# A change to a kernel

A Trainium2 kernel in Tile. Each change is traced through the code before it is run; then its result is given, and at the end why.

## The inputs

From the reference program:

~~~python
D_MODEL = 2048
BATCH = 1
SEQ = 512
DEPTH = 1
CHUNK = 64
N_MIXERS = 4
N_CONV_LAYERS = len(range(0, DEPTH, N_MIXERS))
N_POOL_LAYERS = len(range(1, DEPTH, N_MIXERS))
N_ATT_LAYERS = len(range(2, DEPTH, N_MIXERS))
N_SSM_LAYERS = len(range(3, DEPTH, N_MIXERS))
D_FF = 4 * D_MODEL
CONV_WIDTH = 3
POOL_WINDOWS = (2, 4, 8, 16)
N_POOL_GROUPS = len(POOL_WINDOWS)
POOL_GROUP = D_MODEL // N_POOL_GROUPS
ATT_HEAD_DIM = 128
ATT_HEADS = D_MODEL // ATT_HEAD_DIM
ATT_LEFT_CHUNKS = 8
ATT_PAD = ATT_LEFT_CHUNKS * CHUNK
ATT_BAND = ATT_PAD + CHUNK
REL_CLIP = 256
MASK_VALUE = -1e30
SSM_GROUP = 16
SSM_GROUPS = D_MODEL // SSM_GROUP
SSM_STATE = 64
SSM_BLOCK = 16
SSM_N_BLOCKS = SSM_GROUPS // SSM_BLOCK
DT_MIN = 1e-3
DT_MAX = 1e-1
RMS_EPS = 1e-6
kernel_name = 'interleaved_hybrid_streaming_encoder'
_drawn_inputs = setup_inputs
def setup_inputs(seed: int = 0) -> dict:
    key = jax.random.key(seed)
    ks = jax.random.split(key, 32)
    f32 = jnp.float32
    def nrm(k, shape, scale):
        return jax.random.normal(k, shape, f32) * scale
    nA, nB, nC, nD = N_CONV_LAYERS, N_POOL_LAYERS, N_ATT_LAYERS, N_SSM_LAYERS
    G, N = SSM_GROUPS, SSM_STATE
    inv_d = D_MODEL ** -0.5
    return {
        'x': nrm(ks[0], (BATCH, SEQ, D_MODEL), 1.0),
        'norm_mix': 1.0 + nrm(ks[1], (DEPTH, D_MODEL), 0.02),
        'norm_mlp': 1.0 + nrm(ks[2], (DEPTH, D_MODEL), 0.02),
        'mlp_w1': nrm(ks[3], (DEPTH, D_MODEL, D_FF), inv_d),
        'mlp_w2': nrm(ks[4], (DEPTH, D_FF, D_MODEL), D_FF ** -0.5),
        'conv_w_in': nrm(ks[5], (nA, D_MODEL, 3 * D_MODEL), inv_d),
        'conv_w': nrm(ks[6], (nA, CONV_WIDTH, D_MODEL), CONV_WIDTH ** -0.5),
        'conv_w_out': nrm(ks[7], (nA, D_MODEL, D_MODEL), inv_d),
        'pool_w_in': nrm(ks[8], (nB, D_MODEL, D_MODEL), inv_d),
        'pool_w_group': nrm(ks[9], (nB, N_POOL_GROUPS, POOL_GROUP, POOL_GROUP), POOL_GROUP ** -0.5),
        'pool_scale': 1.0 + nrm(ks[10], (nB, D_MODEL), 0.1),
        'att_w_qkv': nrm(ks[11], (nC, D_MODEL, 3 * D_MODEL), inv_d),
        'att_q_norm': 1.0 + nrm(ks[12], (nC, ATT_HEAD_DIM), 0.02),
        'att_k_norm': 1.0 + nrm(ks[13], (nC, ATT_HEAD_DIM), 0.02),
        'att_rel_bias': nrm(ks[14], (nC, ATT_HEADS, 2 * REL_CLIP + 1), 0.5),
        'att_w_out': nrm(ks[15], (nC, D_MODEL, D_MODEL), inv_d),
        'ssm_a_re': -0.5 + nrm(ks[16], (nD, G, N), 0.01),
        'ssm_a_im': math.pi * jnp.arange(N, dtype=f32) + nrm(ks[17], (nD, G, N), 0.01),
        'ssm_log_dt': jax.random.uniform(ks[18], (nD, G), f32, math.log(DT_MIN), math.log(DT_MAX)),
        'ssm_b_re': nrm(ks[19], (nD, G, N, SSM_GROUP), (2 * SSM_GROUP) ** -0.5),
        'ssm_b_im': nrm(ks[20], (nD, G, N, SSM_GROUP), (2 * SSM_GROUP) ** -0.5),
        'ssm_c_re': nrm(ks[21], (nD, G, SSM_GROUP, N), (2 * N) ** -0.5 * 4.0),
        'ssm_c_im': nrm(ks[22], (nD, G, SSM_GROUP, N), (2 * N) ** -0.5 * 4.0),
        'ssm_d': nrm(ks[23], (nD, D_MODEL), 1.0),
        'ssm_w_glu': nrm(ks[24], (nD, D_MODEL, 2 * D_MODEL), inv_d),
    }
def setup_inputs(seed=0):
    import zlib
    import numpy as np
    out = dict(_drawn_inputs(seed))
    spreads = {}
    factors = {'norm_mlp': 3.657}
    for name, (base, spread) in spreads.items():
        noise = np.random.default_rng([zlib.crc32(name.encode()), seed]).standard_normal(out[name].shape)
        drawn = base * np.exp(spread * noise) if base else spread * noise
        out[name] = __import__('jax').numpy.asarray(drawn.astype(out[name].dtype))
    for name, factor in factors.items():
        out[name] = (out[name] * factor).astype(out[name].dtype)
    return out
~~~

## The kernel

This version passes the check below.

~~~python
from contextlib import ExitStack
import concourse.bass as bass
import concourse.tile as tile
from concourse import mybir
from concourse.masks import make_identity
from concourse._compat import with_exitstack
F32 = mybir.dt.float32
F32R = mybir.dt.float32r
AF = mybir.ActivationFunctionType
ALU = mybir.AluOpType
P = 128
D = 2048
S = 512
DFF = 8192
KT = D // P
NP = KT // 2
HS = S // 2
GC = 256
XC = 512
NG = D // GC
NCH = DFF // D
QK = 4
WARM = 22
RING = 3
RMS_EPS = 1e-6
Y11, T1, T2, Y22, T3, Y21, T4 = range(7)
X11, S1, S2, S4, S3, X12, X22 = range(7)
@with_exitstack
def trunk_kernel(
    ctx: ExitStack,
    tc: tile.TileContext,
    x: bass.AP,
    norm_mix: bass.AP,
    norm_mlp: bass.AP,
    mlp_w1: bass.AP,
    mlp_w2: bass.AP,
    conv_w_in: bass.AP,
    conv_w: bass.AP,
    conv_w_out: bass.AP,
    out: bass.AP,
):
    nc = tc.nc
    x, out = x[0], out[0]
    w_in, w_out = conv_w_in[0], conv_w_out[0]
    w1, w2 = mlp_w1[0], mlp_w2[0]
    act, dve, pe = nc.scalar, nc.vector, nc.tensor
    dram = ctx.enter_context(tc.tile_pool(name="dram", bufs=1, space=bass.MemoryType.DRAM))
    cst = ctx.enter_context(tc.tile_pool(name="cst", bufs=1))
    wp = ctx.enter_context(tc.tile_pool(name="wp", bufs=2))
    psum = ctx.enter_context(tc.tile_pool(name="psum", bufs=8, space=bass.MemoryType.PSUM))
    x_res = dram.tile([NG, P, 2 * S], F32, name="x_res")
    x_mid = [dram.tile([NG, P, 2 * S], F32, name=f"x_mid{i}") for i in range(NCH)]
    t_mid = dram.tile([NP, P, 4, HS], F32, name="t_mid")
    hidden = [dram.tile([NP, P, 8, HS], F32, name=f"hidden{i}") for i in range(NCH)]
    cst.tile([P, 224], F32, name="lead")
    ident = cst.tile([P, P], F32, name="ident")
    ones = cst.tile([P, P], F32, name="ones")
    rows = cst.tile([5 * KT, P], F32, name="rows")
    par = cst.tile([P, P], F32, name="par")
    rbc = cst.tile([P, S], F32, name="rbc")
    ssq = cst.tile([P, S], F32, name="ssq")
    def gain(which, kt):
        return par[:, which * KT + kt : which * KT + kt + 1]
    def tap(i, kt):
        return par[:, (2 + i) * KT + kt : (2 + i) * KT + kt + 1]
    def split(hi, lo, src):
        act.copy(hi, src)
        dve.tensor_tensor(out=lo, in0=src, in1=hi.bitcast(F32), op=ALU.subtract)
    def bank():
        return psum.tile([P, S], F32, tag="acc", name="acc")
    def squares(xk, first, pool):
        if first:
            act.activation(ssq, xk, AF.Square)
        else:
            sq = pool.tile([P, S], F32, tag="sq", name="sq")
            act.activation(sq, xk, AF.Square)
            dve.tensor_tensor(out=ssq, in0=ssq, in1=sq, op=ALU.add)
    def token_factors(pool):
        total = bank()
        pe.matmul(total, ones, ssq, start=True, stop=True)
        m = pool.tile([P, S], F32, tag="sq", name="m")
        t = pool.tile([P, S], F32, tag="sq", name="t")
        dve.tensor_scalar(m, total, 1.0 / D, RMS_EPS, op0=ALU.mult, op1=ALU.add)
        act.activation(t, m, AF.Sqrt)
        dve.reciprocal(rbc, t)
        dve.tensor_tensor(out=t, in0=rbc, in1=rbc, op=ALU.mult)
        dve.tensor_tensor(out=t, in0=t, in1=m, op=ALU.mult)
        dve.tensor_scalar(t, t, -0.5, 1.5, op0=ALU.mult, op1=ALU.add)
        dve.tensor_tensor(out=rbc, in0=rbc, in1=t, op=ALU.mult)
    def load(w, r0, c0):
        r = wp.tile([P, KT, GC], F32, tag="r", name="r")
        for k in range(0, KT, QK):
            src = w[r0 + k * P : r0 + (k + QK) * P, c0 : c0 + GC]
            nc.sync.dma_start(r[:, k : k + QK, :], src.rearrange("(k p) c -> p k c", p=P))
        return r
    def operand(src, shape):
        hi = wp.tile(shape, F32R, tag="whi", name="whi", bufs=RING)
        lo = wp.tile(shape, F32R, tag="wlo", name="wlo", bufs=RING)
        split(hi, lo, src)
        return hi, lo
    def unit(acc, r, k0, a_hi, a_lo, k_first=False):
        hi, lo = operand(r[:, k0 : k0 + QK, :], [P, QK, GC])
        js, ks = range(2), range(QK)
        for j, k in [(j, k) for k in ks for j in js] if k_first else [(j, k) for j in js for k in ks]:
            cs = slice(j * P, (j + 1) * P)
            a, b = a_hi[:, k0 + k, :], a_lo[:, k0 + k, :]
            first, last = k0 + k == 0, k0 + k == KT - 1
            pe.matmul(acc[j], hi[:, k, cs], a, start=first, stop=False)
            pe.matmul(acc[j], hi[:, k, cs], b, start=False, stop=False)
            pe.matmul(acc[j], lo[:, k, cs], a, start=False, stop=last)
    def plain(w, c0, a_hi, a_lo):
        acc = [bank() for _ in range(2)]
        r = load(w, 0, c0)
        for k0 in range(0, KT, QK):
            unit(acc, r, k0, a_hi, a_lo)
        return acc
    def quarters(r):
        v = r.rearrange("p (k h) c -> p k h c", h=2)
        x11, x12, x21, x22 = v[:, :, 0, :P], v[:, :, 1, :P], v[:, :, 0, P:], v[:, :, 1, P:]
        shape = [P, NP, P]
        s_a = wp.tile(shape, F32, tag="s", name="s")
        s_b = wp.tile(shape, F32, tag="s", name="s")
        def tt(o, a, b, op=ALU.subtract):
            dve.tensor_tensor(out=o, in0=a, in1=b, op=op)
        tt(s_a, x21, x22, ALU.add)
        yield X11, operand(x11, shape)
        tt(s_b, s_a, x11)
        yield S1, operand(s_a, shape)
        yield S2, operand(s_b, shape)
        tt(s_a, x12, s_b)
        yield S4, operand(s_a, shape)
        tt(x21, x11, x21)
        yield S3, operand(x21, shape)
        yield X12, operand(x12, shape)
        yield X22, operand(x22, shape)
    def fast(r, forms, c):
        bx, by, bz = (bank()[:, :HS] for _ in range(3))
        sums = {X11: bx, S1: bz, S2: bx, S4: bz, S3: bx, X12: by, X22: bx}
        t0, t1 = slice(0, HS), slice(HS, S)
        for i, (hi, lo) in quarters(r):
            acc = sums[i]
            f_hi, f_lo = forms[i]
            for k in range(NP):
                first, last = k == 0 and i in (X11, S1, X12), k == NP - 1
                pe.matmul(acc, hi[:, k, :], f_hi[:, k, :], start=first, stop=False, skip_group_check=True)
                pe.matmul(acc, hi[:, k, :], f_lo[:, k, :], start=False, stop=False, skip_group_check=True)
                pe.matmul(acc, lo[:, k, :], f_hi[:, k, :], start=False, stop=last, skip_group_check=True)
            if i == X11:
                act.copy(c[:, 0, t0], acc)
            elif i == S1:
                act.copy(c[:, 1, t1], acc)
            elif i == S2:
                act.copy(c[:, 0, t1], acc)
            elif i == X22:
                act.copy(c[:, 1, t0], acc)
            else:
                o = {S4: c[:, 0, t1], S3: c[:, 1, t1], X12: c[:, 0, t0]}[i]
                dve.tensor_tensor(out=o, in0=acc, in1=o, op=ALU.add)
    def differences(q):
        for o, a, b in ((4, 1, 0), (5, 3, 4), (6, 3, 1), (7, 2, 5)):
            dve.tensor_tensor(out=q[:, o, :], in0=q[:, a, :], in1=q[:, b, :], op=ALU.subtract)
    PLACE = {Y11: 0, Y21: 2, Y22: 3, T1: 4, T2: 5, T3: 6, T4: 7}
    es_h = ExitStack()
    hp = es_h.enter_context(tc.tile_pool(name="hp", bufs=1))
    h_hi = hp.tile([P, KT, S], F32R, name="h_hi")
    h_lo = hp.tile([P, KT, S], F32R, name="h_lo")
    cw = es_h.enter_context(tc.tile_pool(name="cw", bufs=2))
    dve.memset(ones, 1.0)
    dve.memset(rows, 0.0)
    make_identity(nc, ident)
    act.dma_start(rows[:KT], norm_mix[0].rearrange("(k p) -> k p", p=P))
    act.dma_start(rows[KT : 2 * KT], norm_mlp[0].rearrange("(k p) -> k p", p=P))
    act.dma_start(rows[2 * KT :], conv_w[0].rearrange("t (k p) -> (t k) p", p=P))
    warm = bank()
    for _ in range(WARM):
        pe.matmul(warm[:, :P], ones, ones, start=True, stop=True)
    pc = bank()
    pe.transpose(pc[:, : 5 * KT], rows, ident[: 5 * KT, : 5 * KT])
    dve.tensor_copy(par[:, : 5 * KT], pc[:, : 5 * KT])
    parts = [D, 2 * D, 0]
    acc_n = [[bank() for _ in range(2)] for _ in range(2)]
    r_n = [wp.tile([P, KT, GC], F32, tag="r", name="r") for _ in range(2)]
    XK = XC // P
    with tc.tile_pool(name="xin", bufs=2, side="right", reuse_waits="tile") as xin:
        for c in range(D // XC):
            xn = xin.tile([P, S // P, XC], F32, tag="xn", name="xn")
            for b in range(S // P):
                nc.sync.dma_start(
                    xn[:, b, :], x[b * P : (b + 1) * P, c * XC : (c + 1) * XC]
                )
            for i in range(2):
                src = w_in[c * XC : (c + 1) * XC, parts[i] : parts[i] + GC]
                nc.sync.dma_start(
                    r_n[i][:, c * XK : (c + 1) * XK, :], src.rearrange("(k p) c -> p k c", p=P)
                )
            for j in range(0, XK, 2):
                xs = xin.tile([P, 2, S], F32, tag="xs", name="xs")
                for i in range(2):
                    kt = c * XK + j + i
                    pt = bank()
                    for b in range(S // P):
                        pe.transpose(
                            pt[:, b * P : (b + 1) * P], xn[:, b, (j + i) * P : (j + i + 1) * P], ident
                        )
                    act.activation(h_hi[:, kt, :], pt, AF.Copy, scale=gain(0, kt))
                    dve.scalar_tensor_tensor(
                        out=h_lo[:, kt, :], in0=pt, scalar=gain(0, kt),
                        in1=h_hi[:, kt, :].bitcast(F32), op0=ALU.mult, op1=ALU.subtract,
                    )
                    dve.tensor_copy(xs[:, i, :], pt)
                    squares(xs[:, i, :], kt == 0, cw)
                nc.sync.dma_start(x_res[(c * XK + j) // 2], xs.rearrange("p i t -> p (i t)"))
            for i in range(2):
                unit(acc_n[i], r_n[i], c * XK, h_hi, h_lo, k_first=c == 0)
        token_factors(cw)
    with tc.tile_pool(name="gp", bufs=1, side="right", reuse_waits="tile") as gp:
        g_hi = gp.tile([P, KT, S], F32R, name="g_hi")
        g_lo = gp.tile([P, KT, S], F32R, name="g_lo")
        pad = 16
        for n in range(NG):
            def part(i):
                if n == 0 and i < 2:
                    return acc_n[i]
                return plain(w_in, parts[i] + n * GC, h_hi, h_lo)
            acc_c = part(0)
            us = []
            for j in range(2):
                u = cw.tile([P, pad + S], F32, tag="u", name="u")
                dve.memset(u[:, pad - 2 : pad], 0.0)
                dve.tensor_tensor(out=u[:, pad:], in0=acc_c[j], in1=rbc, op=ALU.mult)
                us.append(u)
            acc_v = part(1)
            cvs = []
            for j in range(2):
                kt, u = n * 2 + j, us[j]
                cv = cw.tile([P, S], F32, tag="cv", name="cv")
                dve.tensor_tensor(out=cv, in0=acc_v[j], in1=rbc, op=ALU.mult)
                dve.tensor_tensor(out=u[:, pad:], in0=u[:, pad:], in1=cv, op=ALU.mult)
                act.activation(cv, u[:, pad - 2 : pad - 2 + S], AF.Copy, scale=tap(0, kt))
                for i in (1, 2):
                    dve.scalar_tensor_tensor(
                        out=cv, in0=u[:, pad - 2 + i : pad - 2 + i + S], scalar=tap(i, kt), in1=cv,
                        op0=ALU.mult, op1=ALU.add,
                    )
                dve.tensor_tensor(out=cv, in0=cv, in1=rbc, op=ALU.mult)
                cvs.append(cv)
            acc_b = part(2)
            for j in range(2):
                kt, cv = n * 2 + j, cvs[j]
                dve.tensor_tensor(out=cv, in0=acc_b[j], in1=cv, op=ALU.mult)
                split(g_hi[:, kt, :], g_lo[:, kt, :], cv)
        es_h.close()
        fa = ctx.enter_context(tc.tile_pool(name="fa", bufs=1, reuse_waits="tile"))
        def form(pool, i):
            return tuple(
                pool.tile([P, NP, HS], F32R, tag=f"f{n}{i}", name=f"f{n}") for n in ("hi", "lo")
            )
        forms = {i: form(fa, i) for i in (Y11, Y21, Y22)}
        with tc.tile_pool(name="ow", bufs=2, reuse_waits="tile") as ow:
            for n in range(NG):
                xt = ow.tile([P, 2, S], F32, tag="xt", name="xt")
                nc.sync.dma_start(xt.rearrange("p i t -> p (i t)"), x_res[n])
                acc = plain(w_out, n * GC, g_hi, g_lo)
                q = ow.tile([P, 8, HS], F32, tag="q", name="q")
                for j in range(2):
                    xk = xt[:, j, :]
                    dve.tensor_tensor(out=xk, in0=acc[j], in1=xk, op=ALU.add)
                    act.activation(
                        q[:, 2 * j : 2 * j + 2, :].rearrange("p h t -> p (h t)"), xk, AF.Copy,
                        scale=gain(1, 2 * n + j),
                    )
                nc.sync.dma_start(x_mid[0][n], xt.rearrange("p i t -> p (i t)"))
                for i in (Y11, Y21, Y22):
                    hi, lo = forms[i]
                    split(hi[:, n, :], lo[:, n, :], q[:, PLACE[i], :])
                differences(q)
                nc.sync.dma_start(t_mid[n], q[:, 4:, :])
                for j in range(2):
                    squares(xt[:, j, :], n + j == 0, ow)
    fb = ctx.enter_context(tc.tile_pool(name="fb", bufs=1, side="right", reuse_waits="tile"))
    home = {i: fa if i in (Y11, Y21, Y22) else fb for i in range(7)}
    def read(i, src, pool):
        f = pool.tile([P, NP, HS], F32, tag="q", name="f")
        nc.sync.dma_start(f, src.rearrange("k p t -> p k t"))
        made = form(home[i], i)
        split(*made, f)
        return made
    with tc.tile_pool(name="mw", bufs=2, reuse_waits="tile") as mw:
        for i, k in ((T1, 0), (T2, 1), (T3, 2), (T4, 3)):
            forms[i] = read(i, t_mid[:, :, k, :], mw)
        token_factors(mw)
        for n in range(DFF // GC):
            c = mw.tile([P, 2, S], F32, tag="c", name="c")
            fast(load(w1, 0, n * GC), forms, c)
            r = rbc.unsqueeze(1).to_broadcast([P, 2, S])
            dve.scalar_tensor_tensor(out=c, in0=c, scalar=0.0, in1=r, op0=ALU.max, op1=ALU.mult)
            q = mw.tile([P, 8, HS], F32, tag="q", name="q")
            act.activation(
                q[:, :4, :].rearrange("p q t -> p (q t)"), c.rearrange("p i t -> p (i t)"), AF.Square
            )
            differences(q)
            nc.sync.dma_start(hidden[n // NP][n % NP], q)
    with tc.tile_pool(name="vw", bufs=2, reuse_waits="tile") as vw:
        def finish(n, c):
            o = vw.tile([P, S // P, GC], F32, tag="o", name="o", bufs=1)
            for b in range(0, S // P, 2):
                pt = bank()
                for i in range(2):
                    for j in range(2):
                        pe.transpose(
                            pt[:, i * GC + j * P : i * GC + (j + 1) * P],
                            c[:, j, (b + i) * P : (b + i + 1) * P], ident,
                        )
                act.copy(o[:, b : b + 2, :].rearrange("p b c -> p (b c)"), pt)
            act.dma_start(out[:, n * GC : (n + 1) * GC].rearrange("(b p) c -> p b c", p=P), o)
        done = None
        for ch in range(NCH):
            for i in range(7):
                forms[i] = read(i, hidden[ch][:, :, PLACE[i], :], vw)
            for n in range(NG):
                xt = vw.tile([P, 2, S], F32, tag="xt", name="xt")
                nc.sync.dma_start(xt.rearrange("p i t -> p (i t)"), x_mid[ch][n])
                c = vw.tile([P, 2, S], F32, tag="c", name="c")
                fast(load(w2, ch * D, n * GC), forms, c)
                dve.tensor_tensor(out=c, in0=c, in1=xt, op=ALU.add)
                if ch < NCH - 1:
                    nc.sync.dma_start(x_mid[ch + 1][n], c.rearrange("p i t -> p (i t)"))
                else:
                    if done:
                        finish(*done)
                    done = n, c
        finish(*done)
_INS = [
    "x", "norm_mix", "norm_mlp", "mlp_w1", "mlp_w2", "conv_w_in", "conv_w", "conv_w_out",
]
_OUTS = [((1, S, D), "float32")]
def kernel(**inputs):
    import numpy as _np
    import concourse.bacc as _bacc
    import concourse.tile as _tile
    from concourse import mybir as _mybir
    from concourse.bass_utils import run_bass_kernel_spmd as _run
    nc = _bacc.Bacc("TRN2", target_bir_lowering=False, num_devices=1, dynamic_dma_scratch_size=1024)
    arrays, args = {}, []
    for name in _INS:
        a = _np.ascontiguousarray(inputs[name])
        arrays[f"in_{name}_dram"] = a
        args.append(nc.dram_tensor(f"in_{name}_dram", a.shape, _mybir.dt.from_np(a.dtype), kind="ExternalInput").ap())
    for i, (shape, dtype) in enumerate(_OUTS):
        dt = _mybir.dt.from_np(_np.dtype(dtype))
        args.append(nc.dram_tensor(f"out_{i}_dram", shape, dt, kind="ExternalOutput").ap())
    with _tile.TileContext(nc) as tc:
        trunk_kernel(tc, *args)
    r = _run(nc, [arrays], core_ids=[0])
    got = tuple(r.results[0][f"out_{i}_dram"] for i in range(len(_OUTS)))
    return got[0]
~~~

## The check

Each version is built for the chip and then run in the instruction-level simulator with its race detector on. The run must end, and the outputs must be finite and agree with the reference within bounds. A version can fail by a data race, a semaphore race, a deadlock, NaN or inf, wrong values, a read of memory that it has not written, or a refusal by the build. The simulator fills memory that was never written with NaN and refuses most reads of bytes that still belong to an earlier tile. Tile gives a tile its slot at its first write; tiles of one tag take their slots in the order in which the code first writes them, while other ready work may be reordered; a deadlock over slots is found when the kernel is built.

## Change 1, to the kernel above

~~~diff
--- before.py
+++ after.py
@@ -22,8 +22,11 @@
 QK = 4
 WARM = 22
 RING = 3
+LEAD = 2
 RMS_EPS = 1e-6
-Y11, T1, T2, Y22, T3, Y21, T4 = range(7)
+Y11, T1, T2, Y22, T3, Y21, T4, Y12 = range(8)
+PLACE = {Y11: 0, Y12: 1, Y21: 2, Y22: 3, T1: 4, T2: 5, T3: 6, T4: 7}
+HOME = {Y11: 0, Y12: 1, T1: 1, Y21: 2, Y22: 3}
 X11, S1, S2, S4, S3, X12, X22 = range(7)
 @with_exitstack
 def trunk_kernel(
@@ -50,15 +53,23 @@
     psum = ctx.enter_context(tc.tile_pool(name="psum", bufs=8, space=bass.MemoryType.PSUM))
     x_res = dram.tile([NG, P, 2 * S], F32, name="x_res")
     x_mid = [dram.tile([NG, P, 2 * S], F32, name=f"x_mid{i}") for i in range(NCH)]
-    t_mid = dram.tile([NP, P, 4, HS], F32, name="t_mid")
+    gated = dram.tile([NP, P, 8, HS], F32, name="gated")
+    normed = dram.tile([NP, P, 8, HS], F32, name="normed")
     hidden = [dram.tile([NP, P, 8, HS], F32, name=f"hidden{i}") for i in range(NCH)]
-    cst.tile([P, 224], F32, name="lead")
     ident = cst.tile([P, P], F32, name="ident")
     ones = cst.tile([P, P], F32, name="ones")
-    rows = cst.tile([5 * KT, P], F32, name="rows")
     par = cst.tile([P, P], F32, name="par")
     rbc = cst.tile([P, S], F32, name="rbc")
     ssq = cst.tile([P, S], F32, name="ssq")
+    cst.tile([P, 80], F32, name="ahead")
+    quart = [cst.tile([P, 4, NP, HS], F32R, name=f"q_{n}") for n in ("hi", "lo")]
+    sums = [cst.tile([P, 2, NP, HS], F32R, name=f"t_{n}") for n in ("hi", "lo")]
+    cst.tile([P, 16], F32, name="behind")
+    last_sum = [cst.tile([P, NP, HS], F32R, name=f"u_{n}") for n in ("hi", "lo")]
+    def form(i):
+        if i == T4:
+            return last_sum
+        return [quart[n][:, HOME[i]] if i in HOME else sums[n][:, i == T3] for n in range(2)]
     def gain(which, kt):
         return par[:, which * KT + kt : which * KT + kt + 1]
     def tap(i, kt):
@@ -68,18 +79,10 @@
         dve.tensor_tensor(out=lo, in0=src, in1=hi.bitcast(F32), op=ALU.subtract)
     def bank():
         return psum.tile([P, S], F32, tag="acc", name="acc")
-    def squares(xk, first, pool):
-        if first:
-            act.activation(ssq, xk, AF.Square)
-        else:
-            sq = pool.tile([P, S], F32, tag="sq", name="sq")
-            act.activation(sq, xk, AF.Square)
-            dve.tensor_tensor(out=ssq, in0=ssq, in1=sq, op=ALU.add)
-    def token_factors(pool):
+    def token_factors(tile):
         total = bank()
         pe.matmul(total, ones, ssq, start=True, stop=True)
-        m = pool.tile([P, S], F32, tag="sq", name="m")
-        t = pool.tile([P, S], F32, tag="sq", name="t")
+        m, t = tile("m"), tile("t")
         dve.tensor_scalar(m, total, 1.0 / D, RMS_EPS, op0=ALU.mult, op1=ALU.add)
         act.activation(t, m, AF.Sqrt)
         dve.reciprocal(rbc, t)
@@ -98,22 +101,17 @@
         lo = wp.tile(shape, F32R, tag="wlo", name="wlo", bufs=RING)
         split(hi, lo, src)
         return hi, lo
-    def unit(acc, r, k0, a_hi, a_lo, k_first=False):
-        hi, lo = operand(r[:, k0 : k0 + QK, :], [P, QK, GC])
+    def plain_operand(r, k0):
+        return operand(r[:, k0 : k0 + QK, :], [P, QK, GC])
+    def plain_products(acc, w, k0, k_first):
+        hi, lo = w
         js, ks = range(2), range(QK)
         for j, k in [(j, k) for k in ks for j in js] if k_first else [(j, k) for j in js for k in ks]:
-            cs = slice(j * P, (j + 1) * P)
-            a, b = a_hi[:, k0 + k, :], a_lo[:, k0 + k, :]
-            first, last = k0 + k == 0, k0 + k == KT - 1
-            pe.matmul(acc[j], hi[:, k, cs], a, start=first, stop=False)
+            cs, kt = slice(j * P, (j + 1) * P), k0 + k
+            a, b = (quart[i][:, kt % 2 * 2 : kt % 2 * 2 + 2, kt // 2, :] for i in range(2))
+            pe.matmul(acc[j], hi[:, k, cs], a, start=kt == 0, stop=False)
             pe.matmul(acc[j], hi[:, k, cs], b, start=False, stop=False)
-            pe.matmul(acc[j], lo[:, k, cs], a, start=False, stop=last)
-    def plain(w, c0, a_hi, a_lo):
-        acc = [bank() for _ in range(2)]
-        r = load(w, 0, c0)
-        for k0 in range(0, KT, QK):
-            unit(acc, r, k0, a_hi, a_lo)
-        return acc
+            pe.matmul(acc[j], lo[:, k, cs], a, start=False, stop=kt == KT - 1)
     def quarters(r):
         v = r.rearrange("p (k h) c -> p k h c", h=2)
         x11, x12, x21, x22 = v[:, :, 0, :P], v[:, :, 1, :P], v[:, :, 0, P:], v[:, :, 1, P:]
@@ -122,66 +120,254 @@
         s_b = wp.tile(shape, F32, tag="s", name="s")
         def tt(o, a, b, op=ALU.subtract):
             dve.tensor_tensor(out=o, in0=a, in1=b, op=op)
-        tt(s_a, x21, x22, ALU.add)
-        yield X11, operand(x11, shape)
-        tt(s_b, s_a, x11)
-        yield S1, operand(s_a, shape)
-        yield S2, operand(s_b, shape)
-        tt(s_a, x12, s_b)
-        yield S4, operand(s_a, shape)
-        tt(x21, x11, x21)
-        yield S3, operand(x21, shape)
-        yield X12, operand(x12, shape)
-        yield X22, operand(x22, shape)
-    def fast(r, forms, c):
-        bx, by, bz = (bank()[:, :HS] for _ in range(3))
-        sums = {X11: bx, S1: bz, S2: bx, S4: bz, S3: bx, X12: by, X22: bx}
+        add = {
+            S1: lambda: tt(s_a, x21, x22, ALU.add),
+            S2: lambda: tt(s_b, s_a, x11),
+            S4: lambda: tt(s_a, x12, s_b),
+            S3: lambda: tt(x21, x11, x21),
+        }
+        src = {X11: x11, S1: s_a, S2: s_b, S4: s_a, S3: x21, X12: x12, X22: x22}
+        return add, {i: lambda t=t: operand(t, shape) for i, t in src.items()}
+    def differences(q):
+        def tt(o, a, b):
+            dve.tensor_tensor(out=q[:, o, :], in0=q[:, a, :], in1=q[:, b, :], op=ALU.subtract)
+        tt(slice(4, 8, 2), slice(1, 4, 2), slice(0, 2))
+        tt(5, 3, 4)
+        tt(7, 2, 5)
+    steps = []
+    between = {}
+    def at(i, fn, *args):
+        between.setdefault(i, []).append((fn, args))
+    loads = []
+    def new_block(w, r0, c0, n):
+        box = {"start": len(steps), "end": len(steps) + n}
+        at(loads[-2]["end"] - LEAD - 1 if len(loads) > 1 else -1, lambda: box.update(r=load(w, r0, c0)))
+        loads.append(box)
+        return box
+    def tile_c(box):
+        box["c"] = mw.tile([P, 2, S], F32, tag="c", name="c")
+        return box["c"]
+    def plain(w, r0, c0):
+        box = new_block(w, r0, c0, KT // QK)
+        def multiply(op, k0):
+            if k0 == 0:
+                box["acc"] = [bank() for _ in range(2)]
+            plain_products(box["acc"], op, k0, k_first=True)
+        def out(k0):
+            if k0 == KT - QK:
+                c = tile_c(box)
+                for j in range(2):
+                    act.copy(c[:, j, :], box["acc"][j])
+        for k0 in range(0, KT, QK):
+            steps.append((
+                lambda: None,
+                lambda k0=k0: plain_operand(box["r"], k0),
+                lambda op, k0=k0: multiply(op, k0),
+                lambda k0=k0: out(k0),
+            ))
+        return box
+    def fast(w, r0, c0, late=False):
+        box = new_block(w, r0, c0, 7)
         t0, t1 = slice(0, HS), slice(HS, S)
-        for i, (hi, lo) in quarters(r):
-            acc = sums[i]
-            f_hi, f_lo = forms[i]
+        def add(i):
+            if "made" not in box:
+                box["made"] = quarters(box["r"])
+            if late and i in (S1, S2):
+                if i == S2:
+                    box["made"][0][S1]()
+                    box["made"][0][S2]()
+            else:
+                box["made"][0].get(i, lambda: None)()
+        def multiply(op, i):
+            if i == X11:
+                bx, by, bz = (bank()[:, :HS] for _ in range(3))
+                box["acc"] = {X11: bx, S1: bz, S2: bx, S4: bz, S3: bx, X12: by, X22: bx}
+            acc = box["acc"][i]
+            hi, lo = op
+            f_hi, f_lo = form(i)
             for k in range(NP):
                 first, last = k == 0 and i in (X11, S1, X12), k == NP - 1
                 pe.matmul(acc, hi[:, k, :], f_hi[:, k, :], start=first, stop=False, skip_group_check=True)
                 pe.matmul(acc, hi[:, k, :], f_lo[:, k, :], start=False, stop=False, skip_group_check=True)
                 pe.matmul(acc, lo[:, k, :], f_hi[:, k, :], start=False, stop=last, skip_group_check=True)
-            if i == X11:
-                act.copy(c[:, 0, t0], acc)
-            elif i == S1:
-                act.copy(c[:, 1, t1], acc)
-            elif i == S2:
-                act.copy(c[:, 0, t1], acc)
-            elif i == X22:
-                act.copy(c[:, 1, t0], acc)
+        def out(i):
+            acc = box["acc"][i]
+            c = tile_c(box) if i == X11 else box["c"]
+            o = {
+                X11: c[:, 0, t0], S1: c[:, 1, t1], S2: c[:, 0, t1], S4: c[:, 0, t1],
+                S3: c[:, 1, t1], X12: c[:, 0, t0], X22: c[:, 1, t0],
+            }[i]
+            if i in (S4, S3, X12):
+                dve.tensor_tensor(out=o, in0=acc, in1=o, op=ALU.add)
             else:
-                o = {S4: c[:, 0, t1], S3: c[:, 1, t1], X12: c[:, 0, t0]}[i]
-                dve.tensor_tensor(out=o, in0=acc, in1=o, op=ALU.add)
-    def differences(q):
-        for o, a, b in ((4, 1, 0), (5, 3, 4), (6, 3, 1), (7, 2, 5)):
-            dve.tensor_tensor(out=q[:, o, :], in0=q[:, a, :], in1=q[:, b, :], op=ALU.subtract)
-    PLACE = {Y11: 0, Y21: 2, Y22: 3, T1: 4, T2: 5, T3: 6, T4: 7}
-    es_h = ExitStack()
-    hp = es_h.enter_context(tc.tile_pool(name="hp", bufs=1))
-    h_hi = hp.tile([P, KT, S], F32R, name="h_hi")
-    h_lo = hp.tile([P, KT, S], F32R, name="h_lo")
-    cw = es_h.enter_context(tc.tile_pool(name="cw", bufs=2))
-    dve.memset(ones, 1.0)
-    dve.memset(rows, 0.0)
-    make_identity(nc, ident)
-    act.dma_start(rows[:KT], norm_mix[0].rearrange("(k p) -> k p", p=P))
-    act.dma_start(rows[KT : 2 * KT], norm_mlp[0].rearrange("(k p) -> k p", p=P))
-    act.dma_start(rows[2 * KT :], conv_w[0].rearrange("t (k p) -> (t k) p", p=P))
-    warm = bank()
-    for _ in range(WARM):
-        pe.matmul(warm[:, :P], ones, ones, start=True, stop=True)
-    pc = bank()
-    pe.transpose(pc[:, : 5 * KT], rows, ident[: 5 * KT, : 5 * KT])
-    dve.tensor_copy(par[:, : 5 * KT], pc[:, : 5 * KT])
+                act.copy(o, acc)
+        for i in (X11, X12, S2, S1, S3, S4, X22) if late else range(7):
+            steps.append((
+                lambda i=i: add(i),
+                lambda i=i: box["made"][1][i](),
+                lambda op, i=i: multiply(op, i),
+                lambda i=i: out(i),
+            ))
+        return box
+    def tile_q(name):
+        return mw.tile([P, 8, HS], F32, tag="q", name=name, bufs=3)
+    def tile_x(name="xt"):
+        return mw.tile([P, 2, 16 + S], F32, tag="xt", name=name)
+    def fetch(box, src, i):
+        box[i] = tile_q("f")
+        nc.sync.dma_start(box[i], src[:, :, PLACE[i], :].rearrange("k p t -> p k t"))
+    def settle(box, i):
+        split(*form(i), box.pop(i))
+    def fetch_pairs(box, src, k, n):
+        box[k] = tile_q("f")
+        for i in range(n):
+            nc.sync.dma_start(box[k][:, 4 * i : 4 * i + 4, :], src[k + i, :, :4, :])
+    def settle_pairs(box, k, n):
+        f = box.pop(k).rearrange("p (k q) t -> p q k t", q=4)[:, :, :n, :]
+        split(*(quart[i][:, :, k : k + n, :] for i in range(2)), f)
+    def settle_last(box):
+        split(*(quart[i][:, :, NP - 1, :] for i in range(2)), box["q"][:, :4, :])
+    def pass_over(last, first, src):
+        s, f, box = last["start"], first["start"], {}
+        at(s - 2, fetch_pairs, box, src, 0, 2)
+        at(s, fetch_pairs, box, src, 2, 2)
+        at(s + 1, settle_pairs, box, 0, 2)
+        at(s + 1, fetch_pairs, box, src, 4, 2)
+        at(s + 2, settle_pairs, box, 2, 2)
+        at(s + 3, settle_pairs, box, 4, 2)
+        at(s + 3, fetch_pairs, box, src, 6, 1)
+        at(f, settle_pairs, box, 6, 1)
+        at(f, settle_last, last)
+        box = {}
+        at(f + 1, fetch, box, src, T2)
+        at(f + 2, fetch, box, src, T3)
+        at(f + 3, settle, box, T2)
+        at(f + 3, fetch, box, src, T1)
+        at(f + 3, settle, box, T3)
+        at(f + 3, fetch, box, src, T4)
+        at(f + 4, settle, box, T1)
+        at(f + 6, settle, box, T4)
+    def exchange(start, src, reads):
+        box = {}
+        for i in range(7):
+            at(start + reads[i], fetch, box, src, i)
+        for i, t in enumerate((2, 3, 4, 6, 9, 10, 11)):
+            at(start + t, settle, box, i)
+    wide = lambda t: t.unsqueeze(1).to_broadcast([P, 2, S])
+    flat = lambda t: t.rearrange("p i t -> p (i t)")
+    def tt(o, a, b, op):
+        dve.tensor_tensor(out=o, in0=a, in1=b, op=op)
+    def keep(box, dst):
+        nc.sync.dma_start(dst, box["q"])
+    def conv(n, box_c, box_v, d):
+        e = box_v["end"]
+        def product():
+            tt(box_v["c"], box_c["c"], box_v["c"], ALU.mult)
+        def factor():
+            u = box_v["u"] = tile_x("u")
+            dve.memset(u[:, :, 14:16], 0.0)
+            tt(u[:, :, 16:], box_v["c"], wide(ssq), ALU.mult)
+        def taps():
+            u = box_v["u"]
+            cv = box_v["cv"] = tile_x("cv")[:, :, :S]
+            for j in range(2):
+                act.activation(cv[:, j, :], u[:, j, 14 : 14 + S], AF.Copy, scale=tap(0, 2 * n + j))
+                for i in (1, 2):
+                    dve.scalar_tensor_tensor(
+                        out=cv[:, j, :], in0=u[:, j, 14 + i : 14 + i + S], scalar=tap(i, 2 * n + j),
+                        in1=cv[:, j, :], op0=ALU.mult, op1=ALU.add,
+                    )
+        at(e, product)
+        at(e + d, factor)
+        at(e + d + 1, taps)
+    def gate(n, box_v, box, d):
+        def product():
+            q = box["q"] = tile_q("q")
+            tt(box["c"], box["c"], box_v["cv"], ALU.mult)
+            tt(q[:, :4, :].rearrange("p (i h) t -> p i (h t)", h=2), box["c"], wide(rbc), ALU.mult)
+        at(box["end"] + d, product)
+        at(box["end"] + d, lambda: differences(box["q"]))
+        at(box["end"] + d + 1, keep, box, gated[n])
+    def residual(n, box, d):
+        def fetch_x():
+            box["x"] = tile_x()[:, :, :S]
+            nc.sync.dma_start(box["x"], x_res[n].rearrange("p (i t) -> p i t", i=2))
+        def product():
+            q, xt = tile_q("q"), box["x"]
+            box["q"] = q
+            tt(xt, box["c"], xt, ALU.add)
+            for j in range(2):
+                act.activation(
+                    q[:, 2 * j : 2 * j + 2, :].rearrange("p h t -> p (h t)"), xt[:, j, :], AF.Copy,
+                    scale=gain(1, 2 * n + j),
+                )
+            differences(q)
+        def rest():
+            xt, c = box["x"], box["c"]
+            nc.sync.dma_start(x_mid[0][n].rearrange("p (i t) -> p i t", i=2), xt)
+            act.activation(c, xt, AF.Square)
+            for j in range(2):
+                if n + j == 0:
+                    tt(ssq, c[:, 0, :], c[:, 1, :], ALU.add)
+                elif n:
+                    tt(ssq, ssq, c[:, j, :], ALU.add)
+        at(box["start"] + 1, fetch_x)
+        at(box["end"] + d, product)
+        at(box["end"] + d + 1, keep, box, normed[n])
+        at(box["end"] + d + 1, rest)
+    def squared_relu(n, box):
+        def product():
+            c = box["c"]
+            q = box["q"] = tile_q("q")
+            dve.scalar_tensor_tensor(out=c, in0=c, scalar=0.0, in1=wide(rbc), op0=ALU.max, op1=ALU.mult)
+            act.activation(q[:, :4, :].rearrange("p q t -> p (q t)"), flat(c), AF.Square)
+        at(box["end"] + 2, product)
+        at(box["end"] + 3, lambda: differences(box["q"]))
+        at(box["end"] + 4, keep, box, hidden[n // NP][n % NP])
+    def add_up(ch, n, box):
+        def fetch_x():
+            box["x"] = tile_x()[:, :, :S]
+            nc.sync.dma_start(box["x"], x_mid[ch][n].rearrange("p (i t) -> p i t", i=2))
+        def product():
+            tt(box["c"], box["c"], box["x"], ALU.add)
+        def finish():
+            c = box["c"]
+            o = tile_q("o").rearrange("p a t -> p (a t)")[:, : S // P * GC]
+            o = o.rearrange("p (b c) -> p b c", b=S // P)
+            for b in range(0, S // P, 2):
+                pt = bank()
+                for i in range(2):
+                    for j in range(2):
+                        pe.transpose(
+                            pt[:, i * GC + j * P : i * GC + (j + 1) * P],
+                            c[:, j, (b + i) * P : (b + i + 1) * P], ident,
+                        )
+                act.copy(o[:, b : b + 2, :].rearrange("p b c -> p (b c)"), pt)
+            nc.sync.dma_start(out[:, n * GC : (n + 1) * GC].rearrange("(b p) c -> p b c", p=P), o)
+        at(box["start"] + 2, fetch_x)
+        at(box["end"] + 2, product)
+        if ch < NCH - 1:
+            at(box["end"] + 3, lambda: nc.sync.dma_start(x_mid[ch + 1][n], flat(box["c"])))
+        else:
+            at(box["end"] + 4, finish)
     parts = [D, 2 * D, 0]
-    acc_n = [[bank() for _ in range(2)] for _ in range(2)]
-    r_n = [wp.tile([P, KT, GC], F32, tag="r", name="r") for _ in range(2)]
-    XK = XC // P
-    with tc.tile_pool(name="xin", bufs=2, side="right", reuse_waits="tile") as xin:
+    with tc.tile_pool(name="xin", bufs=2) as xin:
+        rows = xin.tile([5 * KT, P], F32, name="rows", bufs=1)
+        dve.memset(ones, 1.0)
+        dve.memset(rows, 0.0)
+        make_identity(nc, ident)
+        act.dma_start(rows[:KT], norm_mix[0].rearrange("(k p) -> k p", p=P))
+        act.dma_start(rows[KT : 2 * KT], norm_mlp[0].rearrange("(k p) -> k p", p=P))
+        act.dma_start(rows[2 * KT :], conv_w[0].rearrange("t (k p) -> (t k) p", p=P))
+        warm = bank()
+        for _ in range(WARM):
+            pe.matmul(warm[:, :P], ones, ones, start=True, stop=True)
+        pc = bank()
+        pe.transpose(pc[:, : 5 * KT], rows, ident[: 5 * KT, : 5 * KT])
+        dve.tensor_copy(par[:, : 5 * KT], pc[:, : 5 * KT])
+        acc_n = [[bank() for _ in range(2)] for _ in range(2)]
+        r_n = [wp.tile([P, KT, GC], F32, tag="r", name="r") for _ in range(2)]
+        XK = XC // P
         for c in range(D // XC):
             xn = xin.tile([P, S // P, XC], F32, tag="xn", name="xn")
             for b in range(S // P):
@@ -202,134 +388,124 @@
                         pe.transpose(
                             pt[:, b * P : (b + 1) * P], xn[:, b, (j + i) * P : (j + i + 1) * P], ident
                         )
-                    act.activation(h_hi[:, kt, :], pt, AF.Copy, scale=gain(0, kt))
+                    hi, lo = (quart[n][:, 2 * i : 2 * i + 2, kt // 2, :] for n in range(2))
+                    pt = pt.rearrange("p (h t) -> p h t", h=2)
+                    act.activation(hi, pt, AF.Copy, scale=gain(0, kt))
                     dve.scalar_tensor_tensor(
-                        out=h_lo[:, kt, :], in0=pt, scalar=gain(0, kt),
-                        in1=h_hi[:, kt, :].bitcast(F32), op0=ALU.mult, op1=ALU.subtract,
+                        out=lo, in0=pt, scalar=gain(0, kt), in1=hi.bitcast(F32),
+                        op0=ALU.mult, op1=ALU.subtract,
                     )
-                    dve.tensor_copy(xs[:, i, :], pt)
-                    squares(xs[:, i, :], kt == 0, cw)
-                nc.sync.dma_start(x_res[(c * XK + j) // 2], xs.rearrange("p i t -> p (i t)"))
+                    dve.tensor_copy(xs[:, i, :].rearrange("p (h t) -> p h t", h=2), pt)
+                    if kt == 0:
+                        act.activation(ssq, xs[:, i, :], AF.Square)
+                    else:
+                        sq = xin.tile([P, S], F32, tag="sq", name="sq")
+                        act.activation(sq, xs[:, i, :], AF.Square)
+                        tt(ssq, ssq, sq, ALU.add)
+                nc.sync.dma_start(x_res[(c * XK + j) // 2], flat(xs))
             for i in range(2):
-                unit(acc_n[i], r_n[i], c * XK, h_hi, h_lo, k_first=c == 0)
-        token_factors(cw)
-    with tc.tile_pool(name="gp", bufs=1, side="right", reuse_waits="tile") as gp:
-        g_hi = gp.tile([P, KT, S], F32R, name="g_hi")
-        g_lo = gp.tile([P, KT, S], F32R, name="g_lo")
-        pad = 16
+                plain_products(acc_n[i], plain_operand(r_n[i], c * XK), c * XK, k_first=c == 0)
+        token_factors(lambda name: xin.tile([P, S], F32, tag="sq", name=name))
+        tt(ssq, rbc, rbc, ALU.mult)
+    mw = ctx.enter_context(tc.tile_pool(name="mw", bufs=2, reuse_waits="tile"))
+    def early():
+        for i in range(2):
+            c = tile_c(boxes[i])
+            for j in range(2):
+                act.copy(c[:, j, :], acc_n[i][j])
+    def normed_quarter(box, i):
+        for k in range(NP):
+            act.activation(box[i][:, k, :], box[i][:, k, :], AF.Copy, scale=gain(0, 2 * k + (i in (Y21, Y22))))
+    boxes = [{"end": 0}, {"end": 0}]
+    at(0, early)
+    trios = []
+    for n in range(NG):
+        trio = []
+        for i in range(3):
+            if n == 0 and i < 2:
+                trio.append(boxes[i])
+            elif (n, i) in ((0, 2), (1, 0), (NG - 1, 2)):
+                trio.append(plain(w_in, 0, parts[i] + n * GC))
+            else:
+                trio.append(fast(w_in, 0, parts[i] + n * GC, late=(n, i) == (1, 1)))
+            if i == 1:
+                conv(n, *trio, 0 if n in (0, NG - 1) else 2)
+        gate(n, *trio[1:], 0 if n in (0, NG - 1) else 2)
+    in_last = trio[2]
+    x_q = x_res.rearrange("n p (q t) -> n p q t", q=4)
+    hb = {}
+    def fetch_h(i):
+        hb[i] = tile_q("f")
+        nc.sync.dma_start(hb[i], x_q[:, :, PLACE[i], :].rearrange("k p t -> p k t"))
+    def difference(o, a, b):
+        tt(hb[o], hb[a], hb[b], ALU.subtract)
+    def settle_h(i, o):
+        split(*form(o), hb.pop(i))
+    at(0, fetch_h, Y12)
+    at(0, fetch_h, Y11)
+    at(1, normed_quarter, hb, Y12)
+    at(1, normed_quarter, hb, Y11)
+    at(1, fetch_h, Y22)
+    at(2, difference, Y11, Y12, Y11)
+    at(2, normed_quarter, hb, Y22)
+    at(3, difference, Y12, Y22, Y12)
+    at(3, settle_h, Y12, T3)
+    at(4, difference, Y22, Y22, Y11)
+    at(5, fetch_h, Y21)
+    at(5, lambda: split(*form(T2), hb[Y22]))
+    at(7, normed_quarter, hb, Y21)
+    at(8, settle_h, Y11, T1)
+    at(9, difference, Y21, Y21, Y22)
+    at(10, settle_h, Y21, T4)
+    at(in_last["start"] - 9, fetch_h, Y12)
+    at(in_last["start"] - 6, normed_quarter, hb, Y12)
+    at(in_last["start"] - 4, settle_h, Y12, Y12)
+    for n in range(NG):
+        if n in (0, NG - 1):
+            box = plain(w_out, 0, n * GC)
+        else:
+            box = fast(w_out, 0, n * GC, late=n == 1)
+        if n == 0:
+            pass_over(in_last, box, gated)
+        if n == NG - 1:
+            back = {}
+            at(box["start"] - 8, fetch, back, gated, Y12)
+            at(box["start"] - 4, settle, back, Y12)
+        residual(n, box, 0 if n >= NG - 2 else 2)
+    for n in range(DFF // GC):
+        last, box = box, fast(w1, 0, n * GC, late=n == 1) if n else plain(w1, 0, n * GC)
+        if n == 0:
+            pass_over(last, box, normed)
+            at(box["start"] + 2, token_factors, lambda name: tile_x(name)[:, 0, :S])
+        if n == DFF // GC - 1:
+            exchange(box["start"], hidden[0], (-2, -1, 2, 3, 4, 5, 6))
+        squared_relu(n, box)
+    for ch in range(NCH):
+        if ch:
+            exchange(box["start"], hidden[ch], (-2, -1, 0, 2, 3, 4, 6))
         for n in range(NG):
-            def part(i):
-                if n == 0 and i < 2:
-                    return acc_n[i]
-                return plain(w_in, parts[i] + n * GC, h_hi, h_lo)
-            acc_c = part(0)
-            us = []
-            for j in range(2):
-                u = cw.tile([P, pad + S], F32, tag="u", name="u")
-                dve.memset(u[:, pad - 2 : pad], 0.0)
-                dve.tensor_tensor(out=u[:, pad:], in0=acc_c[j], in1=rbc, op=ALU.mult)
-                us.append(u)
-            acc_v = part(1)
-            cvs = []
-            for j in range(2):
-                kt, u = n * 2 + j, us[j]
-                cv = cw.tile([P, S], F32, tag="cv", name="cv")
-                dve.tensor_tensor(out=cv, in0=acc_v[j], in1=rbc, op=ALU.mult)
-                dve.tensor_tensor(out=u[:, pad:], in0=u[:, pad:], in1=cv, op=ALU.mult)
-                act.activation(cv, u[:, pad - 2 : pad - 2 + S], AF.Copy, scale=tap(0, kt))
-                for i in (1, 2):
-                    dve.scalar_tensor_tensor(
-                        out=cv, in0=u[:, pad - 2 + i : pad - 2 + i + S], scalar=tap(i, kt), in1=cv,
-                        op0=ALU.mult, op1=ALU.add,
-                    )
-                dve.tensor_tensor(out=cv, in0=cv, in1=rbc, op=ALU.mult)
-                cvs.append(cv)
-            acc_b = part(2)
-            for j in range(2):
-                kt, cv = n * 2 + j, cvs[j]
-                dve.tensor_tensor(out=cv, in0=acc_b[j], in1=cv, op=ALU.mult)
-                split(g_hi[:, kt, :], g_lo[:, kt, :], cv)
-        es_h.close()
-        fa = ctx.enter_context(tc.tile_pool(name="fa", bufs=1, reuse_waits="tile"))
-        def form(pool, i):
-            return tuple(
-                pool.tile([P, NP, HS], F32R, tag=f"f{n}{i}", name=f"f{n}") for n in ("hi", "lo")
-            )
-        forms = {i: form(fa, i) for i in (Y11, Y21, Y22)}
-        with tc.tile_pool(name="ow", bufs=2, reuse_waits="tile") as ow:
-            for n in range(NG):
-                xt = ow.tile([P, 2, S], F32, tag="xt", name="xt")
-                nc.sync.dma_start(xt.rearrange("p i t -> p (i t)"), x_res[n])
-                acc = plain(w_out, n * GC, g_hi, g_lo)
-                q = ow.tile([P, 8, HS], F32, tag="q", name="q")
-                for j in range(2):
-                    xk = xt[:, j, :]
-                    dve.tensor_tensor(out=xk, in0=acc[j], in1=xk, op=ALU.add)
-                    act.activation(
-                        q[:, 2 * j : 2 * j + 2, :].rearrange("p h t -> p (h t)"), xk, AF.Copy,
-                        scale=gain(1, 2 * n + j),
-                    )
-                nc.sync.dma_start(x_mid[0][n], xt.rearrange("p i t -> p (i t)"))
-                for i in (Y11, Y21, Y22):
-                    hi, lo = forms[i]
-                    split(hi[:, n, :], lo[:, n, :], q[:, PLACE[i], :])
-                differences(q)
-                nc.sync.dma_start(t_mid[n], q[:, 4:, :])
-                for j in range(2):
-                    squares(xt[:, j, :], n + j == 0, ow)
-    fb = ctx.enter_context(tc.tile_pool(name="fb", bufs=1, side="right", reuse_waits="tile"))
-    home = {i: fa if i in (Y11, Y21, Y22) else fb for i in range(7)}
-    def read(i, src, pool):
-        f = pool.tile([P, NP, HS], F32, tag="q", name="f")
-        nc.sync.dma_start(f, src.rearrange("k p t -> p k t"))
-        made = form(home[i], i)
-        split(*made, f)
-        return made
-    with tc.tile_pool(name="mw", bufs=2, reuse_waits="tile") as mw:
-        for i, k in ((T1, 0), (T2, 1), (T3, 2), (T4, 3)):
-            forms[i] = read(i, t_mid[:, :, k, :], mw)
-        token_factors(mw)
-        for n in range(DFF // GC):
-            c = mw.tile([P, 2, S], F32, tag="c", name="c")
-            fast(load(w1, 0, n * GC), forms, c)
-            r = rbc.unsqueeze(1).to_broadcast([P, 2, S])
-            dve.scalar_tensor_tensor(out=c, in0=c, scalar=0.0, in1=r, op0=ALU.max, op1=ALU.mult)
-            q = mw.tile([P, 8, HS], F32, tag="q", name="q")
-            act.activation(
-                q[:, :4, :].rearrange("p q t -> p (q t)"), c.rearrange("p i t -> p (i t)"), AF.Square
-            )
-            differences(q)
-            nc.sync.dma_start(hidden[n // NP][n % NP], q)
-    with tc.tile_pool(name="vw", bufs=2, reuse_waits="tile") as vw:
-        def finish(n, c):
-            o = vw.tile([P, S // P, GC], F32, tag="o", name="o", bufs=1)
-            for b in range(0, S // P, 2):
-                pt = bank()
-                for i in range(2):
-                    for j in range(2):
-                        pe.transpose(
-                            pt[:, i * GC + j * P : i * GC + (j + 1) * P],
-                            c[:, j, (b + i) * P : (b + i + 1) * P], ident,
-                        )
-                act.copy(o[:, b : b + 2, :].rearrange("p b c -> p (b c)"), pt)
-            act.dma_start(out[:, n * GC : (n + 1) * GC].rearrange("(b p) c -> p b c", p=P), o)
-        done = None
-        for ch in range(NCH):
-            for i in range(7):
-                forms[i] = read(i, hidden[ch][:, :, PLACE[i], :], vw)
-            for n in range(NG):
-                xt = vw.tile([P, 2, S], F32, tag="xt", name="xt")
-                nc.sync.dma_start(xt.rearrange("p i t -> p (i t)"), x_mid[ch][n])
-                c = vw.tile([P, 2, S], F32, tag="c", name="c")
-                fast(load(w2, ch * D, n * GC), forms, c)
-                dve.tensor_tensor(out=c, in0=c, in1=xt, op=ALU.add)
-                if ch < NCH - 1:
-                    nc.sync.dma_start(x_mid[ch + 1][n], c.rearrange("p i t -> p (i t)"))
-                else:
-                    if done:
-                        finish(*done)
-                    done = n, c
-        finish(*done)
+            box = fast(w2, ch * D, n * GC)
+            add_up(ch, n, box)
+    def extra(i):
+        for fn, args in between.get(i, ()):
+            fn(*args)
+    with tc.manual_schedule():
+        extra(-1)
+        made = []
+        for i in range(-LEAD - 1, len(steps)):
+            if i >= 0:
+                steps[i][2](made.pop(0))
+            if i >= 1:
+                steps[i - 1][3]()
+            if i + LEAD + 1 < len(steps):
+                steps[i + LEAD + 1][0]()
+            if 0 <= i + LEAD < len(steps):
+                made.append(steps[i + LEAD][1]())
+            if i >= 0:
+                extra(i)
+        steps[-1][3]()
+        for i in range(len(steps), max(between) + 1):
+            extra(i)
 _INS = [
     "x", "norm_mix", "norm_mlp", "mlp_w1", "mlp_w2", "conv_w_in", "conv_w", "conv_w_out",
 ]
~~~

### Trace

1. Hunks in order.
 - Constants: LEAD=2, Y12, PLACE, HOME.
 - DRAM: `t_mid` goes; `gated` and `normed` come.
 - `cst`: `quart`, `sums`, `last_sum` hold the forms; `rows` moves to `xin`.
 - `plain_products` reads `quart`; `quarters` returns closures.
 - `steps`/`between` form a software pipeline: `plain`, `fast(late)`, `pass_over`, `exchange`, `conv`, `gate`, `residual`, `squared_relu`, `add_up`.
 - Tags: `c` 2, `q` 3, `xt` 2, `r` 2, `s` 2, `whi`/`wlo` 3, `acc` 8 banks.
 - The final loop runs under `tc.manual_schedule()`.

2. Space, in bytes per partition. `cst`: 3·512 + 2·2048 + 320 + 65536 + 32768 + 64 + 16384 = 120704. `wp`: 32768 + 24576 + 8192 = 65536. `mw`: c 8192, q 24576, xt 2·4224 = 8448, so 41216. The sum is 227456. 224 KiB less `dynamic_dma_scratch_size=1024` is 228352, leaving 896 bytes if that scratch is the only carveout. The old kernel reached 7040 + 65536 + 114688 + 36864 = 224128, already above 208 KiB, so the smaller carveout is real. `xin` needs 29184 and closes before `mw`. It fits, narrowly.

3. Step numbers. n=0 B plain 0–3; n=1: plain 4–7, late 8–14, fast 15–21; n=2..6 take 21 steps each, to 126; n=7: 127–133, 134–140, plain 141–144. w_out: plain 145–148, late 149–155, fast to 190, plain 191–194. w1: plain 195–198, late 199–205, fast to 415. w2: 416–639. Iteration i does multiply(i), out(i−1), add(i+3), operand(i+2), extra(i).

4. Weights. The load of block k sits in extra(end(k−2)−3). The last operand of block k−2 is step end−1, made in iteration end−3 ahead of that extra, so `r` is free. Blocks 0 and 1 load in `extra(-1)`, before the loop. Every `box["r"]` exists before `quarters` reads it.

5. Are the in-place sums safe? Normal order: S1's operand at t=−1, S4's overwrite of `s_a` at t=0. `x21` changes at t=1, after S1 was formed. Late order: S2's add forms both `s_a` and `s_b`; S1's operand is at t=1; S4's add is at t=2. Closed.

6. PSUM in `fast`: X11 starts bx, X12 by, S1 bz, each a bank of its own, so no `first_mm` clears another group (the Trainium skill's PSUM page: it clears the whole bank over the written quadrants). Late order X11, X12, S2, S1, S3, S4, X22: out(X11) is traced after X12's products and before S2's; out(S2) after S1's and before S3's; out(S3) after S4's and before X22's; out(S1) before S4's. Each intermediate value is read before it grows, and every add into `c` follows its copy. At most two blocks, six banks, plus a transpose bank.

7. Forms for w_in. `difference` gives Y11←Y12−Y11=T1, Y12←Y22−Y12=T3, Y22←Y22−T1=T2, Y21←Y21−T2=T4, matching the old table. T3 settles at 3, T2 at 5, T1 at 8, T4 at 10; they are used at 12, 10, 11, 14. T1 overwrites Y12 in `quart` after plain step 7. Y12 returns at 137, after T1's last use at 135 and before plain step 141. `x_res` viewed as q=4 agrees with PLACE.

8. `pass_over` at s=141, f=145. Pairs k=0,1 settle in extra(142), read by steps 141 (old) and 145 (new). k=2,3 at 143: old 142, new 146. k=4,5 at 144: old 143, new 147. k=6 and the last at 145: old 144, new 148. Does `last["q"]` exist? `gate(7)` was registered first at 145 and fills it, differences too. `gated[7]` is kept at 146, ahead of fetch T2 at 146 by insertion order. T1 settles at 149, after plain step 148, and is used at 152. At 191/195 the same arithmetic holds: `residual(7)` is registered earlier, `normed[6]` is kept at 192 and fetched at 194, Y12 restored at 187 after T1's use at 185.

9. Statistics. `ssq` becomes rbc² and is last read by conv at 141; `residual(0)` rewrites it at 152, the last addition is at 196, and `token_factors` runs at 197. `rbc` is last read as the old factor at 145 and first as the new at 201. n=0, j=1 is skipped because its square is already added.

10. Tags `c` and `xt`. Gate block: B's `c` at e+1, C's released at e. V's is released at e+2, the next C at e+8. Residual `xt`: n=0 from 146 to 152, n=1 from 150, n=2 from 157. Two slots suffice. For `add_up`, `xt` lives s+2 to s+9.

11. Tag `q`, three slots. At 5: Y11, Y22 and gate(0)'s q are live; its keep precedes the fetch of Y21, which takes that slot from the free pool. At 191: pair 0, pair 2 and `residual(6)`, three.

12. `exchange` at 409: Y11 fetched 407, T1 408. At 411 `squared_relu(30)` takes a third `q`, then fetch T2 comes before settle Y11, because all fetches are registered before the settles. A fourth tile then has no slot until a later-traced split. Is that a cycle? The fetch is on sync; the split is on ScalarE and VectorE and needs only Y11's earlier DMA and the products of step 409. Nothing before it on those engines waits for T2. At 412 fetch Y22 similarly waits for T1's split. The later exchanges do the same at s+2, s+3, s+4, s+6. By engine queues this ends. If `manual_schedule` allots slots strictly in whole-program order, it would be a deadlock at build; the deciding code is not printed.

13. Values in the exchange: Y11 overwritten at 411 after use at 409, T1 412/410, T2 413/411, Y22 415/412, T3 418/413, Y21 419/414, T4 420/415; new uses from 416: 416, 417, 418 (T2 settled 413), 419, 420 (T3 418), 421 (419), 422 (420). All in order.

14. Operands. The plain moving operand is [P,2,256], 512 columns, into a 512-column fp32 bank: within the limit. `settle_pairs` has three free dims; the Trainium skill gives `tensor_tensor` three 3-D patterns, and partitions come from dim 0. `sums[n][:, i == T3]` uses a boolean as 0 or 1. GpSimd gets no PSUM operand. `differences`' strided pair gives rows 4 and 6 = q1−q0, q3−q1, as before.

15. Tail: `steps[-1][3]()`, then extras 640–644 cover the last product (642) and finish (644).

16. Weighing: dataflow, PSUM order and lifetimes close. The riskiest access is fetch T2 at 411 into a slot released later in the trace; `settle` on other engines closes it unless slots are allotted in strict global order. The forecast is a pass, with a build-time deadlock as the main alternative and the thin space margin next.

Verdict before the run: it passes the check (chance of passing: 70 in 100).

### Result

The version passed the check. It also gave the right result on a Trainium2 chip.

## Why change 1 passed

A near version deadlocked:

~~~text
DeadlockException: Deadlock detected!
Tile r_1318 (needed by I-1319, InstDMACopy from kernel.py::97) is waiting for a slot of tag 'r' (without tag= or offset=, a tile's tag is its name) of pool 'wp' (bufs=2); all of that tag's slots are held by r_1089, r_854.
Tile c_1211 (needed by I-1212, InstTensorCopy from kernel.py::198) is waiting for a slot of tag 'c' (without tag= or offset=, a tile's tag is its name) of pool 'mw' (bufs=2); all of that tag's slots are held by c_955, c_989.
If the tiles on a line above must be live at the same time, raise bufs= for their tag or give some of them another tag.
  line 521, in kernel: with _tile.TileContext(nc) as tc:
~~~

From that version to this one:

~~~diff
--- before.py
+++ after.py
@@ -173,5 +173,10 @@
             if "made" not in box:
                 box["made"] = quarters(box["r"])
-            box["made"][0].get(i, lambda: None)()
+            if late and i in (S1, S2):
+                if i == S2:
+                    box["made"][0][S1]()
+                    box["made"][0][S2]()
+            else:
+                box["made"][0].get(i, lambda: None)()
         def multiply(op, i):
             if i == X11:
@@ -197,5 +202,5 @@
             else:
                 act.copy(o, acc)
-        for i in (X11, X12, S1, S2, S4, S3, X22) if late else range(7):
+        for i in (X11, X12, S2, S1, S3, S4, X22) if late else range(7):
             steps.append((
                 lambda i=i: add(i),
@@ -258,7 +263,8 @@
         e = box_v["end"]
         def product():
+            tt(box_v["c"], box_c["c"], box_v["c"], ALU.mult)
+        def factor():
             u = box_v["u"] = tile_x("u")
             dve.memset(u[:, :, 14:16], 0.0)
-            tt(box_v["c"], box_c["c"], box_v["c"], ALU.mult)
             tt(u[:, :, 16:], box_v["c"], wide(ssq), ALU.mult)
         def taps():
@@ -272,5 +278,6 @@
                         in1=cv[:, j, :], op0=ALU.mult, op1=ALU.add,
                     )
-        at(e + d, product)
+        at(e, product)
+        at(e + d, factor)
         at(e + d + 1, taps)
     def gate(n, box_v, box, d):
~~~

It could most easily have broken at tag `c`, which has two slots in `mw` and three users per trio. With `d` = 2 and V ending at e, B's X11 copy is issued in iteration e+1, so one of C's and V's tiles must be released before that. `at(e, product)` does it: `tt(box_v["c"], box_c["c"], box_v["c"], ALU.mult)` is C's last read. V's tile then lives to `factor` at e+2 and B's takes C's slot.

In the near version that multiply stood in `product` at `at(e + d, product)`, iteration e+2. The message shows the effect: `c_1211`, needed by the TensorCopy of kernel.py::198 (by the hunk's count, `act.copy(o, acc)` in `fast`), waits while `c_955` and `c_989` hold the tag. They are likely C and V of n=1, the first trio with `d` = 2. The copy blocks ScalarE, whose order `tc.manual_schedule()` fixes. The `hi` copies behind it, VectorE's `lo` subtractions and the multiply after them then cannot run. The wait of `r_1318` is likely a consequence, since the weight splits that free `r` stand behind the same copy.

The rule comes from the message and the code: under a manual schedule, when the tag's slots are full, the releasing reads of all of them must not stand, through engines held to their written order, behind the write that needs a slot; one that stands clear is enough. The reordering in `late` does not bear on this.

The trace in hindsight. The forecast was right. Step 10 decided it: "B's `c` at e+1, C's released at e" is exactly the near version's fault, closed with the right numbers, though in one line and without naming `at(e, product)` as what the change relies on.

Recounted: the 227456 bytes, the step starts up to 416, and the exchange times.

Step 16 ranked another slot wait, T2's fetch at 411, as the riskiest; the passing version has that wait and it resolves. Steps 12 and 16 left open whether slots are allotted strictly in program order, resting on unprinted builder code; the result settles that this pattern builds. It also settles step 2's thin margin, whose carveout was partly inferred.

To carry over. When a software pipeline delays the consumer of a tile under a manual schedule, count for each tag the iteration of the last read against the iteration of the next tile's first write. If the write comes first and the slots are full, check whether in-order engines put the releasing read behind it.
